# A change to a kernel

A Trainium2 kernel in Tile. Each change is traced through the code before it is run; then its result is given, and at the end why.

## The inputs

From the reference program:

~~~python
D_MODEL = 1024
BATCH = 1
SEQ = 1024
DEPTH = 1
GRID_W = 64
CTX_LEN = 256
RET_HEADS = 8
RET_QK_DIM = 64
RET_V_DIM = 128
RET_QK_WIDTH = RET_HEADS * RET_QK_DIM
RET_V_WIDTH = RET_HEADS * RET_V_DIM
CHUNK = 128
ROPE_BASE = 10000.0
FOURIER_GROUPS = 4
FOURIER_GROUP_DIM = 128
FOURIER_WIDTH = FOURIER_GROUPS * FOURIER_GROUP_DIM
Q_OFF = 0
K_OFF = Q_OFF + RET_QK_WIDTH
V_OFF = K_OFF + RET_QK_WIDTH
G_OFF = V_OFF + RET_V_WIDTH
F_OFF = G_OFF + RET_V_WIDTH
IN_COLS = F_OFF + FOURIER_WIDTH
N_BRANCHES = 2
FFN_DIM = 2816
CONV_W = 3
N_MOD = 6
EPS = 1e-6
kernel_name = "hybrid_retention_fourier_convffn_dit_block"
_drawn_inputs = setup_inputs
def setup_inputs(seed: int = 0) -> dict:
    key = jax.random.key(seed)
    ks = jax.random.split(key, 24)
    def nrm(k, shape, scale):
        return jax.random.normal(k, shape, jnp.float32) * scale
    d = D_MODEL
    base_decay = jnp.log(-jnp.log1p(-(2.0 ** (-5.0 - jnp.arange(RET_HEADS, dtype=jnp.float32)))))
    return {
        "x": nrm(ks[0], (BATCH, SEQ, d), 1.0),
        "c": nrm(ks[1], (BATCH, d), 1.0),
        "ctx": nrm(ks[2], (BATCH, CTX_LEN, d), 1.0),
        "c_ctx": nrm(ks[3], (d,), 1.0),
        "w_mod": nrm(ks[4], (DEPTH, d, N_MOD * d), 0.5 * d ** -0.5),
        "b_mod": nrm(ks[5], (DEPTH, N_MOD * d), 0.01),
        "norm1_w": 1.0 + nrm(ks[6], (DEPTH, d), 0.05),
        "w_in": nrm(ks[7], (DEPTH, d, IN_COLS), d ** -0.5),
        "ret_decay_f": base_decay[None] + nrm(ks[8], (DEPTH, RET_HEADS), 0.1),
        "ret_decay_b": base_decay[None] + nrm(ks[9], (DEPTH, RET_HEADS), 0.1),
        "w_ret_out": nrm(ks[10], (DEPTH, RET_V_WIDTH, d), RET_V_WIDTH ** -0.5),
        "w_four_out": nrm(ks[11], (DEPTH, FOURIER_WIDTH, d), FOURIER_WIDTH ** -0.5),
        "w_branch_gate": nrm(ks[12], (DEPTH, d, N_BRANCHES * d), d ** -0.5),
        "b_branch_gate": nrm(ks[13], (DEPTH, N_BRANCHES * d), 0.01),
        "w_out": nrm(ks[14], (DEPTH, d, d), d ** -0.5),
        "norm2_w": 1.0 + nrm(ks[15], (DEPTH, d), 0.05),
        "w_up": nrm(ks[16], (DEPTH, d, 2 * FFN_DIM), d ** -0.5),
        "conv_w": nrm(ks[17], (DEPTH, CONV_W, 2 * FFN_DIM), CONV_W ** -0.5),
        "conv_b": nrm(ks[18], (DEPTH, 2 * FFN_DIM), 0.01),
        "w_down": nrm(ks[19], (DEPTH, FFN_DIM, d), FFN_DIM ** -0.5),
        "final_norm_w": 1.0 + nrm(ks[20], (d,), 0.05),
    }
def setup_inputs(seed=0):
    import zlib
    import numpy as np
    out = dict(_drawn_inputs(seed))
    spreads = {}
    factors = {'b_mod': 4.894, 'norm1_w': 4.289, 'b_branch_gate': 33.104, 'norm2_w': 3.36, 'conv_b': 8.0}
    for name, (base, spread) in spreads.items():
        noise = np.random.default_rng([zlib.crc32(name.encode()), seed]).standard_normal(out[name].shape)
        drawn = base * np.exp(spread * noise) if base else spread * noise
        out[name] = __import__('jax').numpy.asarray(drawn.astype(out[name].dtype))
    for name, factor in factors.items():
        out[name] = (out[name] * factor).astype(out[name].dtype)
    return out
~~~

## The kernel

This version passes the check below. Parts that the changes do not touch are left out, as marked.

~~~python
from contextlib import ExitStack
import concourse.bass as bass
import concourse.tile as tile
from concourse import mybir
from concourse.masks import make_identity
from concourse._compat import with_exitstack
F32 = mybir.dt.float32
F32R = mybir.dt.float32r
I32 = mybir.dt.int32
AF = mybir.ActivationFunctionType
ALU = mybir.AluOpType
PSUM = bass.MemoryType.PSUM
DRAM = bass.MemoryType.DRAM
P = 128
D = 1024
L = 1024
LC = 256
KD = D // P
NT = L // P
H = 8
QK = 64
FF = 2816
NF = FF // P
NH = NF // 2
EPS = 1e-6
GRID_W = 64
T4 = 17
ONACT = (1,1,0,0)
MODS = {"ctx": 1, "ret": 2, "gr": 2, "f": 1, "g": (1, 1, 1, 1, 1, 2, 3), "re": 1}
SUMS = ((0,), (1, 2), (3,), ())
ONPOOL = (3,5)
SPLIT_U = ((1, 0),)
LOG2E = 1.4426950408889634
MAGIC = 12582912.0
LN2_HI = -0.693359375
LN2_LO = 2.12194440e-4
EXP_C = [1.0, 0.5, 1.0 / 6, 1.0 / 24, 1.0 / 120, 1.0 / 720, 1.0 / 5040]
@with_exitstack
def tile_block(ctx: ExitStack, tc: tile.TileContext, a: dict, out: bass.AP):
    nc = tc.nc
    V, S, T, G = nc.vector, nc.scalar, nc.tensor, nc.gpsimd
    dma = nc.sync.dma_start
    def tt(out, in0, in1, op):
        V.tensor_tensor(out=out, in0=in0, in1=in1, op=op)
    def tsc(out, in0, s1, op0, s2=None, op1=None):
        if op1 is None:
            V.tensor_scalar(out=out, in0=in0, scalar1=s1, scalar2=None, op0=op0)
        else:
            V.tensor_scalar(out=out, in0=in0, scalar1=s1, scalar2=s2, op0=op0, op1=op1)
    def stt(out, in0, s, in1, op0, op1):
        V.scalar_tensor_tensor(out=out, in0=in0, scalar=s, in1=in1, op0=op0, op1=op1)
    ADD, SUB, MUL = ALU.add, ALU.subtract, ALU.mult
    edge = ctx.enter_context(tc.tile_pool(name="edge", bufs=1, side="right"))
    V.memset(edge.tile([P, 120], F32, name="edge"), 0.0)
    const = ctx.enter_context(tc.tile_pool(name="const", bufs=1))
    V.memset(const.tile([P, 40], F32, name="base"), 0.0)
    wps = ctx.enter_context(ExitStack())
    wp = wps.enter_context(tc.tile_pool(name="wp", bufs=2, side="right"))
    ops = ctx.enter_context(ExitStack())
    ap = ops.enter_context(tc.tile_pool(name="ap", bufs=4))
    dr = ctx.enter_context(tc.tile_pool(name="dr", bufs=1, space=DRAM))
    ident = const.tile([P, P], F32, name="ident")
    make_identity(nc, ident)
    silrow = const.tile([P, D], F32, name="silrow")
    modc = const.tile([P, 4, KD], F32, name="modc")
    sel = const.tile([P, 2], F32, name="sel")
    bmodc = const.tile([P, 6, KD], F32, name="bmodc")
    norms = const.tile([P, 2, KD], F32, name="norms")
    a1 = const.tile([P, KD, 2], F32, name="a1")
    b1 = const.tile([P, KD, 2], F32, name="b1")
    a2 = const.tile([P, KD], F32, name="a2")
    b2 = modc[:, 2, :]
    bbg = const.tile([P, 16], F32, name="bbg")
    convw = const.tile([P, 2 * NF, 3], F32, name="convw")
    convb = const.tile([P, 2 * NF], F32, name="convb")
    mhalf = const.tile([P, 4], F32, name="mhalf")
    epsc = const.tile([P, 1], F32, name="epsc")
    ycx = silrow[:, :LC]
    V.memset(mhalf, -0.5)
    V.memset(epsc, EPS)
    r_d = dr.tile([H, P, L], F32, name="r_d")
    sr_d = dr.tile([KD, P, L], F32, name="sr_d")
    sf_d = [dr.tile([P, L], F32, name=f"sf_d{m}") for m in range(KD)]
    f_d = [dr.tile([P, L], F32, name=f"f_d{g}") for g in range(4)]
    s_d = {n: [dr.tile([P, L], F32, name=f"{n}_d{q}") for q in range(2)] for n in ("s1", "s2", "s3", "s4")}
    z_d = [[dr.tile([P, L], F32, name=f"z_d{i}{q}") for q in range(4)] for i in range(2)]
    t_d = dr.tile([KD, P, L], F32, name="t_d")
    g_d = [dr.tile([1, L], F32, name=f"g_d{i}") for i in range(2)]
    def split(hi, lo, src):
        S.copy(hi, src)
        tt(lo, src, hi.bitcast(F32), SUB)
    def wload(w, i, name, scale=None, pool=None):
        hi, lo = ((pool or wp).tile([P, 2048], F32R, tag=f"w{n}", name=f"{name}{i}{n}") for n in ("hi", "lo"))
        for s in range(2):
            raw = wp.tile([P, 1024], F32, tag="wraw", bufs=3, name=f"{name}{i}r{s}")
            dma(raw, w[i, s])
            if scale is not None:
                tt(raw, raw, scale, MUL)
            c = slice(s * 1024, s * 1024 + 1024)
            split(hi[:, c], lo[:, c], raw)
        return hi, lo
    def wload_k(w, i, name, k=KD, scale=None, pool=None):
        return view(wload(w, i, name, scale, pool), "p (k n) -> p k n", k=k)
    def mm3(o, l, r, first, last):
        T.matmul(o, l[0], r[0], start=first, stop=False)
        T.matmul(o, l[0], r[1], start=False, stop=False)
        T.matmul(o, l[1], r[0], start=False, stop=last)
    def view(w, rest, **kw):
        return tuple(t.rearrange(rest, **kw) for t in w)
    def pick(w, *idx):
        return tuple(t[idx] for t in w)
    ALL = slice(None)
    def blk(i, n=P):
        return slice(i * n, i * n + n)
    pst = ctx.enter_context(ExitStack())
    pr = [pst.enter_context(tc.tile_pool(name="pr0", bufs=2, space=PSUM))]
    kps = ctx.enter_context(ExitStack())
    kp = kps.enter_context(tc.tile_pool(name="kp", bufs=1, space=PSUM))
    rcount = [0]
    def mmt(name):
        return pm[0].tile([P, 1024], F32, tag="mm", name=name)
    halves = []
    def half():
        if not halves:
            for i in (0, 1):
                ps = rt(f"half{i}")
                halves.extend((ps[:, :256], ps[:, 256:]))
        halves.append(halves.pop(0))
        return halves[-1]
    pm = []
    def rt(name):
        rcount[0] += 1
        return pr[rcount[0] % len(pr)].tile([P, 512], F32, tag="r", name=name)
    def mod_cols(pool, sil, w, j):
        ps = half()
        for s in range(2):
            raw = pool.tile([P, 1024], F32, tag="mraw", bufs=8, name=f"m1_{j}r{s}")
            dma(raw, w[j, s])
            for q in range(4):
                T.matmul(ps[32 * q:32 * q + 32, :], sil[:, 4 * s + q, :], raw[:, blk(q, 256)],
                         start=(s == 0), stop=(s == 1), tile_position=(0, 32 * q))
        rows = pool.tile([P, 256], F32, tag="mrows", bufs=2, name=f"m1_{j}rows")
        S.copy(rows, ps)
        pc = ps[:, 0:4]
        for b in range(2):
            T.matmul(pc[:, 2 * b:2 * b + 2], rows[:, blk(b)], sel, start=True, stop=True)
        tsc(a1[:, j, :], pc[:, 0:2], bmodc[:, 0, j:j + 1], ADD, 1.0, ADD)
        tsc(a1[:, j, :], a1[:, j, :], norms[:, 0, j:j + 1], MUL)
        tsc(b1[:, j, :], pc[:, 2:4], bmodc[:, 1, j:j + 1], ADD)
    def mod_dot(i):
        raw = wp.tile([P, 1024], F32, tag="wraw", bufs=3, name=f"mt{i}")
        dma(raw, a["wmT"][i])
        q, j = divmod(i, KD)
        acc = const.tile([P, 2], F32, tag="modh", bufs=2, name=f"mh{i}")
        for h in range(2):
            c = blk(h, 512)
            V.scalar_tensor_tensor(out=raw[:, c], in0=raw[:, c], scalar=1.0, in1=silrow[:, c], op0=MUL, op1=MUL,
                                   accum_out=acc[:, h:h + 1])
        stt(modc[:, q, j:j + 1], acc[:, 0:1], acc[:, 1:2], bmodc[:, 2 + q, j:j + 1], ADD, ADD)
        if j == KD - 1:
            if q == 1:
                stt(a2, modc[:, 1, :], 1.0, norms[:, 1, :], ADD, MUL)
            elif q != 2:
                ps = rt(f"gt{q}")
                T.transpose(out=ps[0:KD, 0:P], in_=modc[:, q, :], identity=ident)
                row = const.tile([KD, P], F32, tag="grow", name=f"gr{q}")
                S.copy(row, ps[0:KD, 0:P])
                dma(g_d[q // 3].rearrange("a (k p) -> (a k) p", p=P), row)
    def t2(pool, name, n=512, dt=F32, tag="t2"):
        return pool.tile([P, 512], dt, tag=tag, bufs=T2[tag], name=name)[:, :n]
    def expo(dst, x, pool, n, shift, lim):
        t1, tr, ti = (t2(pool, f"e{c}", n, dt, "t2b") for c, dt in (("k", F32), ("r", F32), ("i", I32)))
        tsc(x, x, -lim, ALU.max, 88.0, ALU.min)
        tsc(t1, x, LOG2E, MUL, MAGIC, ADD)
        tsc(t1, t1, -MAGIC, ADD)
        stt(tr, t1, LN2_HI, x, MUL, ADD)
        stt(tr, t1, LN2_LO, tr, MUL, ADD)
        tsc(ti, t1, 127.0 + shift, ADD)
        V.tensor_single_scalar(ti, ti, 23, op=ALU.logical_shift_left)
        tsc(t1, tr, EXP_C[6], MUL)
        for c in EXP_C[5::-1]:
            stt(t1, t1, c, tr, ADD, MUL)
        stt(dst, t1, 1.0, ti.bitcast(F32), ADD, MUL)
    def rstd_bc(pool, ones, slices, n, name, y=None):
        ps = half()
        for k in range(KD):
            sq = t2(pool, f"sq{name}{k}", n)
            q = 32 * (k % 4)
            S.activation(sq, slices[k], AF.Square)
            T.matmul(ps[q:q + 32, :n], ones[:, 0:32], sq, start=(k < 4), stop=(k >= 4), tile_position=(0, q))
        part = t2(pool, f"pt{name}", n)
        S.copy(part, ps[:, :n])
        T.matmul(ps[:, :n], ones[:, 128:256], part, start=True, stop=True)
        if y is None:
            y = pool.tile([P, n], F32, name=f"y{name}")
        u, v = (t2(pool, f"{c}{name}", n) for c in "uv")
        S.activation(y, ps[:, :n], AF.Abs_reciprocal_sqrt, bias=epsc, scale=1.0 / D)
        tsc(v, ps[:, :n], 1.0 / D, MUL, EPS, ADD)
        tt(u, y, y, MUL)
        tt(u, u, v, MUL)
        tsc(u, u, -0.5, MUL, 1.5, ADD)
        tt(y, y, u, MUL)
        return y
    def h_slice(src, y, hi, lo, k, col, on_act):
        m, b = a1[:, k, col:col + 1], b1[:, k, col:col + 1]
        if on_act:
            tt(src, src, y, MUL)
            S.activation(src, src, AF.Identity, bias=b, scale=m)
            split(hi, lo, src)
        else:
            stt(src, src, m, y, MUL, MUL)
            S.activation(hi, src, AF.Identity, bias=b)
            stt(lo, src, b, hi.bitcast(F32), ADD, SUB)
    hT = [tuple(ap.tile([P, KD, 512], F32R, tag="A", name=f"h{t}{n}") for n in "hl") for t in range(2)]
    T2 = {"t2": 5}
    with tc.tile_pool(name="sp", bufs=1) as sp:
        xh = [sp.tile([P, KD, 512], F32, name=f"xh{t}") for t in range(2)]
        ccs = sp.tile([P, KD, 2], F32, name="ccs")
        sil = sp.tile([P, KD, 32], F32, name="sil")
        ones = sp.tile([P, 256], F32, name="ones")
        V.memset(sil, 0.0)
        dma(ccs, a["cc"])
        S.activation(sil[:, :, 0:2], ccs, AF.Silu)
        V.memset(ones[:, 0:128], 1.0)
        V.memset(ones[:, 128:256], 1.0 / 32)
        w0 = [None] * KD
        groups = [(g // 2, blk(g % 2, 256), (2 * g, 2 * g + 1)) for g in range(4)]
        def load_x(g):
            t, c, _ = groups[g]
            for q in range(2):
                dma(xh[t][:, blk(q, 4), c], a["xT"][2 * g + q].rearrange("p (k n) -> p k n", k=4))
        def x_slices(g):
            t, c, _ = groups[g]
            return [xh[t][:, k, c] for k in range(KD)]
        w0t = [tuple(wp.tile([P, 4, 512], F32R, tag=f"w{n}", name=f"w0{i}{n}") for n in ("hi", "lo")) for i in range(2)]
        def load_w0(q):
            raw = wp.tile([P, 1024], F32, tag="wraw", bufs=3, name=f"w0r{q}")
            dma(raw, a["w_qkv0"][q // 2, q % 2])
            raw = raw.rearrange("p (k n) -> p k n", k=2)
            for k in range(2):
                w0[2 * q + k] = pick(w0t[q // 2], ALL, 2 * (q % 2) + k)
            ks = slice(2 * (q % 2), 2 * (q % 2) + 2)
            split(w0t[q // 2][0][:, ks], w0t[q // 2][1][:, ks], raw)
        def k_step(k, n, ps):
            mm3(ps, pick(hT[n // 4], ALL, k, blk(n % 4)), w0[k], k == 0, k == KD - 1)
        def h_step(g, k):
            t, c, _ = groups[g]
            h_slice(xh[t][:, k, c], ys[g], hT[t][0][:, k, c], hT[t][1][:, k, c], k, 0, ONACT[g])
        def k_steps(g, k):
            for n in groups[g][2]:
                k_step(k, n, psk[n])
        def mod(k):
            if k < KD:
                mod_cols(sp, sil, a["wm1"], k)
                if k % 2 == 0:
                    load_w0(k // 2)
        def rms(g):
            c = groups[g][1]
            return rstd_bc(sp, ones, x_slices(g), c.stop - c.start, f"x{g}")
        psk = [kp.tile([P, 512], F32, name=f"pk{n}") for n in range(6)]
# ... lines 261 to 285 left out
        for k in range(1, KD):
# ... lines 287 to 295 left out
            if k == 4:
                cs = [sp.tile([P, 4, 256], F32, tag="mraw", bufs=8, name=f"cs{i}") for i in range(2)]
# ... lines 298 to 314 left out
    def f_proj(g):
        if g % 2 == 0:
            wf[:] = [wload_k(a["w_f"], g // 2, "wf")]
        ps = mmt(f"f{g}")
        for t in range(2):
            for k in range(KD):
                mm3(ps[:, blk(t, 512)], pick(wf[0], ALL, k, blk(g % 2)), pick(hT[t], ALL, k), k == 0, k == KD - 1)
        return ps
    with tc.tile_pool(name="rp", bufs=1) as rp:
        def t4(name, shape=(4, 256), dt=F32):
            return rp.tile([P, *shape], dt, tag="t4", bufs=T4, name=name)
# ... lines 326 to 328 left out
        s0_all = rp.tile([P, H, P], F32, name="s0_all")
        small = rp.tile([P, 2, 128], F32, name="small")
        dec, lg, expc = small[:, 0, 0:32], small[:, 0, 32:64], small[:, 0, 64:70]
        ropec = rp.tile([P, NT, 2, 32], F32, name="ropec")
        decm = rp.tile([P, 4, P], F32, name="decm")
# ... lines 334 to 338 left out
        def decay_tables(p):
            x = t2(rp, f"dx{p}", tag="t2b")
            tab = rp.tile([P, 4, P], F32, tag="tab", bufs=1, name=f"tab{p}")
            for i in range(2):
                h = 2 * p + i
                tsc(x[:, blk(i)], decm[:, 0, :], lg[:, h:h + 1], MUL)
                stt(x[:, blk(i)], decm[:, 1, :], lg[:, 8 + h:9 + h], x[:, blk(i)], MUL, ADD)
                tsc(x[:, blk(2 + i)], decm[:, 2 + i, :], lg[:, 24 + 2 * p + i:25 + 2 * p + i], MUL)
            expo(tab.rearrange("p a b -> p (a b)"), x, rp, 512, -3, 84.0)
            for i in range(2):
                stt(tab[:, i, :], ident, 0.125, tab[:, i, :], MUL, ADD)
            return tab
# ... lines 351 to 364 left out
        def ctx_proj(wk, name):
            ps = rt(name).rearrange("p (n c) -> p n c", n=2)
            for n in range(2):
                for k in range(KD):
                    mm3(ps[:, n, :], pick(hc[k // 4], ALL, k % 4, blk(n)), wk(k), k == 0, k == KD - 1)
            return ps
# ... lines 371 to 385 left out
        def retention(p, qkr, vt, tab, sg):
# ... lines 387 to 423 left out
            for t in range(2):
# ... lines 425 to 440 left out
                for i in range(2):
                    h = 2 * p + i
                    st = rp.tile([P, 4, 6], F32, tag="st", bufs=2, name=f"st{h}{t}")
                    mv = rp.tile([P, 4, 2], F32, tag="mv", bufs=2, name=f"mv{h}{t}")
                    rs = rp.tile([P, 4], F32, tag="rst", bufs=2, name=f"rst{h}{t}")
                    nm = rp.tile([P, 4], F32, tag="nm", bufs=2, name=f"nm{h}{t}")
# ... lines 447 to 467 left out
        def gate_proj(p, w):
            sg = []
            for i in range(2):
                ps = mmt(f"g{p}{i}")
                for t in range(2):
                    for k in range(KD):
                        mm3(ps[:, blk(t, 512)], pick(w, ALL, k, blk(i)), pick(hT[t], ALL, k), k == 0, k == KD - 1)
                sg.append(t4(f"sg{p}{i}", (L,)))
                S.activation(sg[i], ps, AF.Silu)
            return sg
        def qkv_tiles(p):
            return [t4(f"qkr{p}{t}") for t in range(2)], [t4(f"v{p}{t}") for t in range(2)]
# ... lines 480 to 488 left out
        pm.append(pst.enter_context(tc.tile_pool(name="pm", bufs=2, space=PSUM)))
        pr.append(pst.enter_context(tc.tile_pool(name="pr1", bufs=2, space=PSUM)))
# ... lines 491 to 510 left out
        def run_mods(n):
            for _ in range(min(n, len(mods))):
                mod_dot(mods.pop(0))
        for p in range(4):
            w = wload_k(a["w_v"], p, "wvc")
            ctx_state(p, lambda k: pick(w, ALL, k))
            run_mods(MODS["ctx"])
        def sums_k(k):
            A11, A12, A21, A22 = ([v[:, k + 4 * h].bitcast(F32) for v in hT[t]] for t in range(2) for h in range(2))
            s = {n: rp.tile([P, 512], F32, tag="sq", bufs=3, name=f"{n}_{k}") for n in s_d}
            def comb(n, x, *terms):
                for op, y in terms:
                    tt(s[n], x, y, op)
                    x = s[n]
                G.dma_start(s_d[n][k // 2][:, blk(k % 2, 512)], s[n])
            comb("s1", A21[0], (ADD, A22[0]), (ADD, A21[1]), (ADD, A22[1]))
            comb("s2", s["s1"], (SUB, A11[0]), (SUB, A11[1]))
            comb("s3", A11[0], (SUB, A21[0]), (ADD, A11[1]), (SUB, A21[1]))
            comb("s4", A12[0], (SUB, s["s2"]), (ADD, A12[1]))
        retention(0, qkr, vt, tab, sg)
        for k in SUMS[0]:
            sums_k(k)
        for p in range(1, 4):
# ... lines 534 to 548 left out
            retention(p, qkr, vt, tab, sg)
            for k in SUMS[p]:
                sums_k(k)
            run_mods(MODS["ret"])
        for t, n in ((bbg, "bbg"), (convw, "convw"), (convb, "convb")):
            dma(t, a[n])
        w = view(wload(a["w_bg"], 0, "wbr"), "p (j k n) -> p j k n", j=2, k=KD)
        for j in range(2):
            m, ps = 4 * j, mmt(f"gr{4 * j}")
            for t in range(2):
                for k in range(KD):
# ... lines 560 to 562 left out
            G.dma_start(sr_d[m], sr)
        run_mods(MODS["gr"])
        for g in range(2):
            f = t4(f"fc{g}", (L,))
            S.copy(f, f_proj(g))
            G.dma_start(f_d[g], f)
            run_mods(MODS["f"])
    def chain(ps, x, y, first):
        for k in range(4):
            for l, r in ((0, 0), (0, 1), (1, 0)):
                T.matmul(ps, x[:, l, k], y[r][:, k], start=(first and k == 0 and l + r == 0),
                         stop=(k == 3 and l == 1), skip_group_check=True)
    with tc.tile_pool(name="gp", bufs=1, reuse_waits="tile") as gp:
        def wide(name, dt=F32):
            return gp.tile([P, L], dt, tag="F", bufs=4, name=name)
        def rows(name, dt=F32):
            return gp.tile([P, L], dt, tag="c", bufs=4, name=name)
        def t5(name):
            return gp.tile([P, 512], F32, tag="T", bufs=4, name=name)
# ... lines 582 to 584 left out
        for n in ("s2", "s1", "s3"):
            h = gp.tile([P, 2, 4, 512], F32R, name=f"g{n}")
            hops[n] = h[:, 0], h[:, 1]
        fourc = gp.tile([P, 1664], F32, name="fourc")
        cdft = gp.tile([P, 256], F32, name="cdft")[:, 0:129]
        x64 = gp.tile([P, 128], F32, name="x64")[:, 0:20].rearrange("p (a b) -> p a b", b=4)
        dma(fourc, a["fourc"])
        dma(cdft, a["cdft"])
        def s_load(n):
            for q in range(2):
                raw = wide(f"{n}r{q}").rearrange("p (k n) -> p k n", k=2)
                dma(raw, s_d[n][q].rearrange("p (k n) -> p k n", k=2))
                split(hops[n][0][:, 2 * q:2 * q + 2], hops[n][1][:, 2 * q:2 * q + 2], raw)
# ... lines 598 to 604 left out
        def wpair(i, n, tag):
            return wp.tile([P, 2, 2, 512], F32R, tag=tag, name=f"gw{n}{i}")
        def both(t, src):
            split(t[:, :, 0], t[:, :, 1], src)
            return [t[:, j].rearrange("p l (k n) -> p l k n", k=4) for j in range(2)]
        def g_load(i, s):
            graw[i, s] = wp.tile([P, 1024], F32, tag="wraw", bufs=3, name=f"gw{i}r{s}").rearrange("p (h n) -> p h n", h=2)
            dma(graw[i, s], a["w_bg"][i, s].rearrange("p (h n) -> p h n", h=2))
        def g_first(i):
            g_load(i, 0)
            b11, b21 = both(wpair(i, "a", "whi"), graw[i, 0])
            ps = mmt(f"gx{i}")
            gbank[i] = ps[:, 0:512], ps[:, 512:]
            chain(gbank[i][0], b11, hops["a11"], True)
            chain(gbank[i][1], b21, hops["a12"], True)
# ... lines 620 to 649 left out
        def g_out(i, cs):
            for j in range(2):
                m = i % 4 + 4 * j
                c = 8 * (i // 4) + m
                S.activation(cs[j], cs[j], AF.Sigmoid, bias=bbg[:, c:c + 1])
                G.dma_start(sf_d[m] if i // 4 else sr_d[m], cs[j])
        def spectra(g):
            if g % 2 == 0:
                Xs.append(gp.tile([P, 9, P], F32, tag="X", name=f"X{g // 2}"))
            X = Xs[-1]
            f, eo, F = wide(f"f{g}"), wide(f"eo{g}"), wide(f"F{g}")
            dma(f, f_d[g])
            def fold(src, n, c):
                tt(F[:, c + 1:c + n], src[:, 1:n], src[:, 2 * n - 1:n:-1], SUB)
                tt(F[:, c + n:c + 2 * n - 1], src[:, 1:n], src[:, 2 * n - 1:n:-1], ADD)
                S.copy(F[:, c:c + 1], src[:, 0:1])
                S.copy(F[:, c + 2 * n - 1:c + 2 * n], src[:, n:n + 1])
# ... lines 667 to 677 left out
            C, SN = cdft[:, 0:65], cdft[:, 65:129]
# ... lines 679 to 693 left out
        OC, OS, DC, DS, DD, EC, ES = 0, 512, 1024, 1152, 1280, 1408, 1536
        def mirror(ks):
            for k0, step, n, c in ks:
                yield SUB, slice(k0, 512, step), slice(c, c + n)
                yield ADD, slice(L - k0, 512, -step), slice(c, c + n)
        def transform(pr_):
            X = Xs[pr_]
# ... lines 701 to 739 left out
        def place(zn):
            for i in range(2):
                for g in range(4):
                    r = 64 * (g % 2)
                    G.dma_start(z_d[i][2 * (g // 2) + 1][r:r + 1, :], zn[i][g:g + 1, :].bitcast(F32))
# ... lines 745 to 750 left out
        for i in range(1, 8):
# ... lines 752 to 756 left out
            steps[i - 1]()
            run_mods(MODS["g"][i - 1])
        z = [ap.tile([P, 4, L], F32R, tag="A", name=f"z{n}") for n in "hl"]
        for k in range(4):
# ... lines 761 to 775 left out
    pr[:] = [ctx.enter_context(tc.tile_pool(name="px", bufs=8, space=PSUM, reuse_waits="tile"))]
    x2_d = [dr.tile([P, L], F32, name=f"x2_d{n}") for n in range(NT)]
    h_d = [dr.tile([P, L], F32, name=f"h_d{n}") for n in range(4)]
    p_d = [[dr.tile([P, 512], F32, name=f"p_d{q}_{j}") for j in range(NH)] for q in range(7)]
    bp = ops.enter_context(tc.tile_pool(name="bp", bufs=3, reuse_waits="tile"))
    def big(pool, name):
        return pool.tile([P, KD, 512], F32R, tag="A" if pool is ap else "B", name=name)
    def pair(pool, name):
        return pool.tile([P, 2, 4, 512], F32R, tag="A" if pool is ap else "B", name=name)
    def hop_pair(pool, name):
        t = pair(pool, name)
        return t[:, 0], t[:, 1]
    def load_r(t):
        r = tuple(big(ap, f"r{t}{n}") for n in "hl")
        for q in range(4):
            raw = wp.tile([P, 1024], F32, tag="wraw", bufs=3, name=f"rraw{t}{q}")
            raw = raw.rearrange("p (h n) -> p h n", h=2)
            hs = slice(2 * q, 2 * q + 2)
            dma(raw, r_d[hs, :, blk(t, 512)].rearrange("h p n -> p h n"))
            split(r[0][:, hs, :], r[1][:, hs, :], raw)
        return r
    def sum_sq(junk, src, ss, i):
        S.activation(junk, src, AF.Square, accum_out=ss[:, i:i + 1])
    def rms_rstd(ss):
        tt(ss[:, 0:1], ss[:, 0:1], ss[:, 1:2], ADD)
        tsc(ss[:, 0:1], ss[:, 0:1], 1.0 / D, MUL, EPS, ADD)
        G.tensor_tensor(out=ss[:, 0:1], in0=ss[:, 0:1], in1=mhalf[:, 0:1], op=ALU.pow)
        return ss[:, 0:1]
    def ssq(name):
        return const.tile([P, 2], F32, tag="ssq", bufs=8, name=f"ssq{name}")
# ... lines 806 to 809 left out
    def wop(i, name, src, t=None):
        t = t or fw.tile([P, 2, 4, P], F32R, tag="op", bufs=8, name=f"w{name}{i}")
        split(t[:, 0], t[:, 1], src)
        wops[i, name] = t
    def up_load(i, s, raw=None):
        raw = raw or fw.tile([P, 2, 4, P], F32, tag="raw", bufs=3, name=f"u{i}r{s}")
        dma(raw.rearrange("p a k n -> p (a k n)"), a["w_up"][i, s])
        wops[i, s] = raw
    def up_prep0(i):
        wop(i, "b11", wops[i, 0][:, 0])
        wop(i, "b21", wops[i, 0][:, 1])
    def up_first(i):
        bank[i, "x"], bank[i, "z"] = rt(f"x{i}"), rt(f"z{i}")
        chain(bank[i, "x"], wops[i, "b11"], hops["a11"], True)
        chain(bank[i, "z"], wops[i, "b21"], hops["a12"], True)
# ... lines 825 to 839 left out
    with tc.tile_pool(name="mp", bufs=2, reuse_waits="tile") as mp:
        g1 = mp.tile([P, L], F32, tag="g1", bufs=1, name="g1")
        dma(g1, g_d[0].partition_broadcast(P))
        def xn(name, shape=(2, 512)):
            return mp.tile([P, *shape], F32, tag="xn", bufs=6, name=name)
        def wo_mm(ps, y, w, q, n, first, last):
            for k in range(4):
                mm3(ps, pick(y, ALL, 4 * q + k, blk(n)), pick(w, ALL, k), first and k == 0, last and k == 3)
        def wo_out(ps, d, i, ss):
            tt(ps, ps, g1[:, blk(i, 512)], MUL)
            tt(d, d, ps, ADD)
            sum_sq(ps, d, ss, i)
        xrs = {}
        def norm(t, n, acc, ss):
            dma(x2_d[4 * t + n], acc)
            xrs[t, n] = xn(f"xr{t}{n}", (L,))
            S.mul(xrs[t, n], acc, rms_rstd(ss))
# ... lines 857 to 869 left out
            def hop(name, src):
                split(hops[name][0][:, :, blk(n)], hops[name][1][:, :, blk(n)], src)
# ... lines 872 to 890 left out
        for t in range(2):
            y = tuple(big(ap if t == 0 else bp, f"y{t}{n}") for n in "hl")
            for i in range(4):
# ... lines 894 to 898 left out
                for j in range(2):
                    ps = rt(f"re{t}{i}{j}")
                    for k in range(KD):
                        mm3(ps, pick(w, ALL, k, blk(j)), pick(r, ALL, k), k == 0, k == KD - 1)
# ... lines 903 to 905 left out
                    if t == 0:
                        run_mods(MODS["re"])
                    if t == 1 and i < 2:
                        hops_out(0, 2 * i + j)
            acc = [mp.tile([P, L], F32, tag="acc", bufs=4, name=f"acc{4 * t + n}") for n in range(4)]
# ... lines 911 to 933 left out
            def wo_half(h, ns, qs, ws, done):
                pns = {n: rt(f"wo1{h}{n}") for n in ns}
                for q in qs:
                    for n in ns:
                        wo_mm(pns[n], y, ws[q], q, n, q == qs[0], q == qs[1])
                        if q == qs[1]:
                            wo_out(pns[n], acc[n][:, blk(h, 512)], h, sqs[n])
                            if done:
                                norm(t, n, acc[n], sqs[n])
            def wo_load(h):
                return [wload_k(a["w_out"], 2 * h + q, "wo1", 4) for q in range(2)]
# ... lines 945 to 950 left out
            raw = wp.tile([P, 1024], F32, tag="wraw", bufs=3, name="uraw")
            dma(raw, a["w_up"][order[0], 0])
            for j, b in enumerate(("b11", "b21")):
                op = mp.tile([P, 2, 4, P], F32R, tag="acc", bufs=4, name=f"first{b}")
# ... lines 955 to 958 left out
            fw = ops.enter_context(tc.tile_pool(name="fw", bufs=1, side="right", reuse_waits="tile"))
# ... lines 960 to 964 left out
        spare = [mp.tile([P, 2, 4, P], F32, tag="acc", bufs=4, name=f"spare{i}") for i in range(3)]
# ... lines 966 to 970 left out
    with tc.tile_pool(name="ff", bufs=1, reuse_waits="tile") as ff:
        def t5(i, n):
            return ff.tile([P, 4, P], F32, tag="T", bufs=4, name=f"{n}_{i}")
        def up_mm(i):
            x, z, y = bank[i, "x"], bank[i, "z"], rt(f"y{i}")
            ca, cv = (ff.tile([P, L], F32, tag="c", bufs=4, name=f"c{n}{i}") for n in "av")
# ... lines 977 to 990 left out
        def conv(i, ca, cv):
            u = []
            for j, c in ((0, ca), (1, cv)):
                ch = i + NF * j
                tl = ff.tile([P, L], F32, tag="t", bufs=4, name=f"t{i}{j}")
                S.activation(tl, c, AF.Identity, bias=convb[:, ch:ch + 1], scale=convw[:, ch, 1:2])
                stt(tl[:, 1:], c[:, :-1], convw[:, ch, 0:1], tl[:, 1:], MUL, ADD)
                stt(tl[:, :-1], c[:, 1:], convw[:, ch, 2:3], tl[:, :-1], MUL, ADD)
                u.append(tl)
            S.activation(u[0], u[0], AF.Gelu_apprx_tanh)
            tt(u[0], u[0], u[1], MUL)
            return u[0]
        def sums(j, pa, pb):
# ... lines 1004 to 1007 left out
            if j < NH - 1:
                s1, s2, s3 = (ff.tile([P, 512], F32, tag="s", bufs=2, name=f"s{q}_{j}") for q in range(1, 4))
# ... lines 1010 to 1020 left out
        def t5s(i):
            return [t5(i, f"t{q}") for q in range(1, 5)]
        def down_first(k):
            raw = fw.tile([P, 2, 512], F32, tag="raw", bufs=3, name=f"d0raw{k}")
            dma(raw[:, 0], p_d[0][k])
            dma(raw[:, 1], a["w_down"][0, k])
            if k % 2 == 0:
                first.append(pair(bp if k == 4 else ap, f"first{k}"))
            op = first[k // 2][:, k % 2]
            split(op[:, 0:2], op[:, 2:4], raw)
# ... lines 1031 to 1048 left out
    with tc.tile_pool(name="dp", bufs=1, reuse_waits="tile") as dp:
        def dop(tag, name, src):
            t = early.pop(tag, None) or dp.tile([P, 2, 512], F32R, tag=tag, bufs=4, name=name)
            split(t[:, 0], t[:, 1], src)
            return t[:, 0], t[:, 1]
        def a_op(q, k):
            raw = early.pop("pr", None) or dp.tile([P, 512], F32, tag="pr", bufs=8, name=f"pr{q}{k}")
            dma(raw, p_d[q][k])
            return dop("oa", f"oa{q}{k}", raw)
        def step(ps, x, y, first, ns):
            for n in ns:
                for l, r in ((0, 0), (0, 1), (1, 0)):
                    T.matmul(ps[n], x[l][:, blk(n)], y[r], start=(first and l + r == 0), stop=(l == 1),
                             skip_group_check=True)
        N4, K = range(4), range(NH)
        raws, early = {}, {}
        def alloc(*nk):
            for n, k in nk:
                raws[n, k] = dp.tile([P, 512], F32, name=f"d{n}_{k}")
        def draw(n, k):
            dma(raws[n, k], a["w_down"][n, k])
        early["oa"] = dp.tile([P, 2, 512], F32R, tag="oa", bufs=4, name="oa04")
        c = [[dp.tile([P, 512], F32, name=f"c{q}{n}") for n in N4] for q in range(3)]
        for k in range(0, NH, 2):
            d3 = dp.tile([P, 2, 512], F32, tag="d3", bufs=8, name=f"d3_{k}")
            raws[3, k], raws[3, k + 1] = d3[:, 0], d3[:, 1]
        early["ob"] = dp.tile([P, 2, 512], F32R, tag="ob", bufs=4, name="ob04")
        alloc(*((1, k) for k in range(8)))
        early["pr"] = dp.tile([P, 512], F32, tag="pr", bufs=8, name="pr04")
        alloc(*((0, k) for k in (*range(8, NH), *range(8))), *((2, k) for k in K), (1, 8), (1, 9), (1, 10))
        X = [rt(f"dx{n}") for n in N4]
# ... lines 1080 to 1086 left out
        Y = [rt(f"dy{n}") for n in N4]
# ... lines 1088 to 1101 left out
        g2 = dp.tile([P, L], F32, name="g2")
        fnw = dp.tile([P, L], F32, name="fnw")
# ... lines 1104 to 1107 left out
        def tmp(name):
            ring.append(ring.pop(0))
            return ring[-1]
        def add_x2(n, q, h, square=True):
            if n not in x2s:
                x2 = dp.tile([P, 2, 512], F32, tag="d3", bufs=8, name=f"x2_{n}")
                x2s[n] = x2.rearrange("p a b -> p (a b)")
                dma(x2s[n], x2_d[n])
                sss[n] = ssq(f"f{n}")
            cs = blk(q, 512)
            t = tmp(f"ot{n}{q}{square}") if square else h
            tt(t, h, g2[:, cs], MUL)
            tt(x2s[n][:, cs], x2s[n][:, cs], t, ADD)
            if square:
                sum_sq(t, x2s[n][:, cs], sss[n], q)
        def final(n):
            rs = rms_rstd(sss[n])
            for q in range(2):
                cs = blk(q, 512)
                t = tmp(f"out{n}{q}")
                stt(t, x2s[n][:, cs], rs, fnw[:, cs], MUL, MUL)
                dma(out[blk(n), cs], t)
# ... lines 1130 to 1146 left out
        Z = [rt(f"dz{n}") for n in N4]
# ... lines 1148 to 1170 left out
def _layouts(x, c, ctx, c_ctx, w_mod, b_mod, norm1_w, w_in, ret_decay_f, ret_decay_b, w_ret_out, w_four_out,
# ... lines 1172 to 1174 left out
    C = np.ascontiguousarray
    def cols(w, idx):
        kt = w.shape[0] // P
        s = w[:, idx].reshape(kt, P, len(idx)).transpose(1, 0, 2).reshape(P, 2, -1)
        return s.transpose(1, 0, 2)
    def chunks(w, groups):
        return C(np.stack([cols(w, g) for g in groups]))
    def rng(a, n):
        return np.arange(a, a + n)
    o = {}
    xs, cx = x[0], ctx[0]
    o["xT"] = C(xs.T.reshape(2, 4, P, 4, 256).transpose(3, 0, 2, 1, 4).reshape(8, P, 1024))
    o["xn"] = C(xs.reshape(NT, P, D))
# ... lines 1188 to 1240 left out
    def dft(ll, kk, n, fn):
        return fn(2 * np.pi * ((ll[:, None] * kk[None, :]) % n) / n)
# ... lines 1243 to 1257 left out
def kernel(**inputs):
# ... lines 1259 to 1264 left out
    aps = {n: nc.dram_tensor(n, v.shape, mybir.dt.from_np(v.dtype), kind="ExternalInput").ap()
           for n, v in arrays.items()}
    out = nc.dram_tensor("out", (L, D), F32, kind="ExternalOutput").ap()
# ... lines 1268 to 1272 left out
~~~

## The check

Each version is built for the chip and then run in the instruction-level simulator with its race detector on. The run must end, and the outputs must be finite and agree with the reference within bounds. A version can fail by a data race, a semaphore race, a deadlock, NaN or inf, wrong values, a read of memory that it has not written, or a refusal by the build. The simulator fills memory that was never written with NaN and refuses most reads of bytes that still belong to an earlier tile. Tile gives a tile its slot at its first write; tiles of one tag take their slots in the order in which the code first writes them, while other ready work may be reordered; a deadlock over slots is found when the kernel is built.

## Change 1, to the kernel above

~~~diff
--- before.py
+++ after.py
@@ -26,8 +26,8 @@
 GRID_W = 64
 T4 = 17
 ONACT = (1,1,0,0)
-MODS = {"ctx": 1, "ret": 2, "gr": 2, "f": 1, "g": (1, 1, 1, 1, 1, 2, 3), "re": 1}
-SUMS = ((0,), (1, 2), (3,), ())
+MODS = {"ctx": 0, "ret": 3, "gr": 3, "f": 1, "g": (1, 1, 1, 1, 1, 2, 3), "re": 1}
+SUMS = ((), (0, 1), (2, 3), ())
 ONPOOL = (3,5)
 SPLIT_U = ((1, 0),)
 LOG2E = 1.4426950408889634
~~~

### Trace

1. The diff, one hunk, two lines.
- `MODS`: "ctx" 1→0, "ret" 2→3, "gr" 2→3. This moves the `mod_dot` calls. They touch tag "wraw" (bufs=3), "modh" (bufs=2), "grow", PSUM tag "r" through `rt`, `silrow`, `modc`, `a2` and `g_d`.
- `SUMS`: k=0 moves from after retention 0 to after retention 1, and k=2,3 to after retention 2. This touches tag "sq" (bufs=3), reads of `hT` and writes of `s_d`.

2. Is the total of `mod_dot` calls kept? `modc` is [P, 4, KD], so there are 32 indices. The building of `mods` is left out.
- Old: ctx 4×1=4, ret 3×2=6, gr 2, f 2×1=2, giving 14. Then g adds 10 (24), and "re" adds 4×2×1=8 at t=0, giving 32.
- New: ctx 0, ret 3×3=9, gr 3, f 2, giving 14. Then 24, then 32.
- The count at the close of `rp` is 14 in both versions, so every later call has the same index in the same place.

3. Placement, for a list in ascending order.
- Old: ctx 0–3, p=1: 4–5, p=2: 6–7, p=3: 8–9, gr 10–11, f 12, 13.
- New: p=1: 0–2, p=2: 3–5, p=3: 6–8, gr 9–11, f 12, 13.
- Cumulative counts, old 4, 6, 8, 10, 12 and new 0, 3, 6, 9, 12. No call moves earlier, and all are caught up by "gr".

4. Is anything read before its later write?
- `modc[:, 0, :]` is read by the transpose at i=7 (q=0, j=7), after i=0..6 in program order.
- `g_d[0]` is then written after retention 3. Its printed reader is `dma(g1, g_d[0].partition_broadcast(P))` in pool `mp`, far later.
- `a2` is written at i=15, which has not moved. `b2` and `g_d[1]` have not moved either.
- The printed readers of modulation inside `rp` use `a1` and `b1`, which come from `mod_cols`.

5. The alias `ycx = silrow[:, :LC]`. The same bytes hold first the context rstd and then the row that `mod_dot` reads as `in1=silrow[:, c]`.
- In the old order `mod_dot(0)` ran after `ctx_state(0)`, so the write of `silrow` precedes that point.
- The first read now comes three retentions' worth of code later at most (after retention 1), so the write still precedes it. Later reads add no overwrite of `ycx`, since `mod_dot` writes only `raw`, `acc`, `modc`, `a2` and `row`.

6. Can tag "wraw" deadlock? `mod_dot` does `dma(raw, a["wmT"][i])`, then two `scalar_tensor_tensor` on `raw`, and `raw` is dead at return.
- In `wload` each `raw` ends with its `split`, inside the call.
- Three calls in a row take three slots in turn. The third needs only the release of a tile three allocations back, whose readers are all earlier in program order.
- The "g" entry 3 already issues such a run. More to the point, no printed line in `rp` holds a "wraw" tile across a `run_mods`.

7. Tag "modh" with bufs=2 and three calls: mh0 takes slot A, mh1 slot B, and mh2 waits for the `stt(modc[...], acc[:, 0:1], acc[:, 1:2], ...)` of i=0. That instruction precedes it and needs nothing from i=2.

8. PSUM: `rt("gt0")` moves from the end of trip p=2 to the end of trip p=3.
- The tile is written by `T.transpose` and read by `S.copy(row, ps[0:KD, 0:P])` at once.
- The parity of `rcount` flips for the `rt` calls of trip 3, swapping `pr0` and `pr1`. Both are bufs=2 with [P, 512] tiles, and alternation between them is kept, so capacity is four banks either way.
- The next code uses `mmt` from pool `pm`, a separate pool.
- Lines 534–548 and most of `retention` are left out.

9. Coverage of `SUMS`: k=0,1,2,3 appear once each. `s_d[n][k // 2][:, blk(k % 2, 512)]` gives k=0 → q0 columns 0:512, k=1 → q0 512:1024, k=2 → q1 0:512, k=3 → q1 512:1024. All are written before `rp` closes, and `s_load` runs in `gp`. `for k in SUMS[0]` over an empty tuple emits nothing.

10. The reads of `hT` in `sums_k` now come later. `f_proj` and the "gr" loop still read `hT` after retention 3, so the tiles are live and hold the same data.

11. Tag "sq", bufs=3, four tiles per call, first written in the order s1, s2, s3, s4.
- s4 can take the slot of s1. The readers of s1 are its DMA and the first `tt` of "s2", both earlier. s4 reads s2, which keeps its own slot.
- In the next call, s1 can take the slot of s2 (freed after the first `tt` of "s4" and its DMA), s2 that of s3, and s3 that of s4.
- The pairs (0,1) and (2,3) have no cycle. No tile size or `bufs` changes, so no space sum is needed.

12. Weighing. No fault follows from the printed lines, and the arithmetic is unchanged. The riskiest moved access is `rt("gt0")` with the write of `g_d[0]` after retention 3, closed by its only printed reader sitting in `mp`. A small risk remains of a slot cycle in the unprinted lines. The forecast is a pass.

Verdict before the run: it passes the check (chance of passing: 92 in 100).

### Result

The version passed the check. It also gave the right result on a Trainium2 chip.

## Why change 1 passed

A near version produced NaN or inf:

~~~text
NonfiniteError: g_d1_125 has 131072 nan elements, 100%
~~~

From that version to this one:

~~~diff
--- before.py
+++ after.py
@@ -27,5 +27,5 @@
 T4 = 17
 ONACT = (1,1,0,0)
-MODS = {"ctx": 0, "ret": 3, "gr": 2, "f": 1, "g": (0, 0, 0, 0, 0, 4, 6), "re": 1}
+MODS = {"ctx": 0, "ret": 3, "gr": 3, "f": 1, "g": (1, 1, 1, 1, 1, 2, 3), "re": 1}
 SUMS = ((), (0, 1), (2, 3), ())
 ONPOOL = (3,5)
~~~

The change redistributes the `mod_dot` and `sums_k` calls, and it holds because the total of `mod_dot` calls stays 32, one per column of `modc` ([P, 4, KD]). The rule comes from the code: `run_mods` pops only as many entries as `MODS` asks for, and `g_d[1]` is written only under `if j == KD - 1:` with q = 3, that is by `mod_dot(31)`, through `dma(g_d[q // 3].rearrange(...), row)`.

This version: ctx 4×0, ret 3×3, gr 3, f 2×1 give 14; "g" adds 10; "re" adds 4×2×1 = 8; total 32. The value `"gr": 3` makes up the call that ctx and ret lose together (10 before, 9 now).

The near version has `"gr": 2`: 0 + 9 + 2 + 2 = 13. Its "g" tuple `(0, 0, 0, 0, 0, 4, 6)` also sums to 10, so the total is 23 + 8 = 31. One entry is never popped. With an ascending list that entry is 31, and `g_d1` keeps the simulator's NaN fill.

The message fits: `g_d1` is [1, L], and 131072 = 128 × 1024 is a whole row broadcast over P partitions. The reader is likely the load of `g2`, which is left out, as is the building of `mods`. The near version on a chip: not run.

The trace in hindsight. Step 2 decided it: 14, 24, 32 in both versions, recounted. Step 12 ranked `rt("gt0")` riskiest; the near failure points to the count.

False:
- Step 1, "k=2,3 to after retention 2": only k=2 moves; old `SUMS[2]` was already `(3,)`.
- Step 5, "writes only `raw`, `acc`, `modc`, `a2` and `row`": it also writes `ps` and `g_d`. Neither aliases `silrow`, so the conclusion stands.
- Step 4, "The printed readers of modulation inside `rp` use `a1` and `b1`": no printed line inside `rp` reads them. The only printed call of `h_slice` is in `h_step`, under pool `sp`; what `rp` reads of the modulation is left out.

Resting on left-out lines: steps 2 and 3 (length and order of `mods`), step 5 (who writes `silrow` and `ycx`), step 8 (`rt` calls in `retention`), step 10 (the "gr" loop reading `hT`). The successful build settles the doubt about a slot cycle.

To carry over. When a change retunes counts that drain a work list through a capped pop such as `run_mods`, multiply each count by its loop's trips and check that the total still reaches the last entry. Then check that each result with a trigger like `j == KD - 1` is written before its reader.
